# A change to a kernel

A Trainium2 kernel in raw Bass. Each change is traced through the code before it is run; then its result is given, and at the end why.

## The inputs

From the reference program:

~~~python
D_MODEL = 1024
BATCH = 1
SEQ = 1024
DEPTH = 1
DEC_BATCH = 8
DEC_SEQ = 16
PAST_LEN = 512
CHUNK = 64
QUERY_BLOCK = CHUNK
N_HEADS = 8
HEAD_DIM = 64
ATT_WIDTH = N_HEADS * HEAD_DIM
N_IDX_HEADS = 8
IDX_DIM = 64
MAX_TOPK = 256
D_RNN = D_MODEL
N_RNN_BLOCKS = 8
RNN_BLOCK = D_RNN // N_RNN_BLOCKS
CONV_WIDTH = 4
LRU_C = 8.0
N_GROUPS = 4
EXPERTS_PER_GROUP = 4
N_EXPERTS = N_GROUPS * EXPERTS_PER_GROUP
TOP_K_EXPERTS = 2
D_EXPERT = 256
ROPE_THETA = 10000.0
LN_EPS = 1e-5
DN_ALPHA = (2.0 * DEPTH) ** 0.25
DN_BETA = (8.0 * DEPTH) ** -0.25
SPLITS = (ATT_WIDTH, ATT_WIDTH, ATT_WIDTH, N_IDX_HEADS * IDX_DIM, IDX_DIM, N_IDX_HEADS,
          D_RNN, D_RNN, D_MODEL, D_MODEL)
D_IN_PROJ = int(sum(SPLITS))
SPLIT_POINTS = tuple(int(v) for v in np.cumsum(SPLITS)[:-1])
kernel_name = 'hybrid_dsa_rglru_hmoe_stream'
~~~

The reference program's inputs, by name, type and shape:

~~~text
x_prompt: float32 [1, 1024, 1024]
x_sample: float32 [8, 16, 1024]
cache_k: float32 [1, 8, 512, 8, 64]
cache_v: float32 [1, 8, 512, 8, 64]
cache_k_idx: float32 [1, 8, 512, 64]
state_conv: float32 [1, 8, 3, 1024]
state_h: float32 [1, 8, 1024]
w_in: float32 [1, 1024, 6216]
conv_w: float32 [1, 4, 1024]
conv_b: float32 [1, 1024]
w_rg_a: float32 [1, 8, 128, 128]
b_rg_a: float32 [1, 1024]
w_rg_x: float32 [1, 8, 128, 128]
b_rg_x: float32 [1, 1024]
lru_lambda: float32 [1, 1024]
w_branch_attn: float32 [1, 512, 1024]
w_branch_rnn: float32 [1, 1024, 1024]
w_out: float32 [1, 1024, 1024]
ln1_g: float32 [1, 1024]
ln1_b: float32 [1, 1024]
w_router_group: float32 [1, 1024, 4]
b_router_group: float32 [1, 4]
w_router_expert: float32 [1, 1024, 16]
b_router_expert: float32 [1, 16]
w_gate_up: float32 [1, 16, 1024, 512]
w_down: float32 [1, 16, 256, 1024]
ln2_g: float32 [1, 1024]
ln2_b: float32 [1, 1024]
~~~

## The kernel

This version passes the check below. Parts that the changes do not touch are left out, as marked.

~~~python
import numpy as np
import concourse.bass as bass
from concourse import mybir
D = 1024
KB = D // 128
PROMPT, BATCH_S, SEQ_S, PAST = 1024, 8, 16, 512
TP = PROMPT // 128
TOK = PROMPT + BATCH_S * SEQ_S
TT = TOK // 128
H, HD = 8, 64
CHUNK = 64
LS = PAST + SEQ_S
LK = PAST + 128
NSEL_P, NSEL_S = 256, LS // 4
RB, RC = 3, TOK // 3
E, DE = 16, 256
MS = 192
MR = MS // 2
MT_MAX = TOK // MS
ALPHA = 2.0 ** 0.25
EPS = 1e-5
BIG = 1e30
COL = dict(q=0, k=512, v=1024, qi=1536, ki=2048, xr=2120, gr=3144, ga=4168, gb=5192)
ZIN = 6216
CHUNKS = [("qi", 1536, 256), ("qi", 1792, 256), ("kw", 2048, 72), ("q", 0, 256), ("q", 256, 256),
          ("k", 512, 256), ("k", 768, 256), ("v", 1024, 256), ("v", 1280, 256)]
NCH = len(CHUNKS)
NV = 40
def host_constants():
    half = HD // 2
    freqs = (np.float32(10000.0) ** (-np.arange(half, dtype=np.float32) / np.float32(half))).astype(np.float32)
    pos = np.concatenate([np.arange(PROMPT), PAST + np.tile(np.arange(SEQ_S), BATCH_S)]).astype(np.float32)
# ... lines 33 to 41 left out
    misc = np.concatenate([ident, same_q, of_batch, np.tile(prio[None], (128, 1)), eps], axis=1)
# ... lines 43 to 45 left out
def build(nc, I, O):
    f32, f32r, bf16, i32 = mybir.dt.float32, mybir.dt.float32r, mybir.dt.bfloat16, mybir.dt.int32
    ALU, ACT, AX = mybir.AluOpType, mybir.ActivationFunctionType, mybir.AxisListType
    def sb(name, shape, at, dt=f32):
        return nc.alloc_sbuf_tensor_at(name, shape, dt, offset=at)
    sem_names = {}
    def sem(name):
        sem_names[name] = nc.alloc_semaphore(name)
        return sem_names[name]
    def wait(eng, s, v):
        if not isinstance(v, int) or v > 0:
            eng.wait_ge(s, v)
    A0 = 16512
    at = [A0]
    def small(name, shape, dt=f32, size=4):
        n = size
        for s in shape[1:]:
            n *= s
        t = sb(name, shape, at[0], dt)
        at[0] += (n + 31) // 32 * 32
        return t
    ROPE = small("rope", [128, TT, 128])
    MISC = small("misc", [128, 128 + 128 + 8 + 20 + 1])
    IDB = small("ident_bf16", [128, 128], bf16, 2)
    RBM = small("same_query_of_batch_bf16", [128, BATCH_S, 128], bf16, 2)
    JUNK = sb("compare_out", [128, 1024], at[0] - 2048, bf16)
    VEC = small("channel_vectors", [128, KB, NV])
    HB = small("half_gate_biases", [128, KB, 2])
    SPV = small("lru_rate", [128, KB, 8])
    WI = small("index_head_weights", [128, TT, H])
    RBIAS = small("router_bias", [128, 20])
    THR = small("threshold_bits", [128, 7], i32)
    CAND = small("candidate_bits", [128, 7], i32)
    KEEP = small("kept_bits", [128, 7], i32)
    CNT = small("counts", [128, 7])
    MX = small("row_max", [128, 8 * H + BATCH_S])
    NMX = small("minus_row_max", [128, 8 * H + BATCH_S])
    SUMS = small("row_sum", [128, 8 * H + BATCH_S])
    RSUM = small("inverse_row_sum", [128, 8 * H + BATCH_S])
    RTT = small("rope_tmp", [128, 256])
    A1 = at[0]
    IDENT = MISC[:, 0:128]
    SAMEQ = MISC[:, 128:256]
    OFB = MISC[:, 256:264]
    PRIO = MISC[:, 264:284]
    XHo = A1
    XLo = XHo + 36864
    R2 = XLo + 36864
# ... lines 94 to 96 left out
    R6 = R5 + 4 * (4224 + LK) + 2 * LK + 1024
    END = 229344
    XH = sb("x_hi", [128, KB, TOK], XHo, f32r)
    XL = sb("x_lo", [128, KB, TOK], XLo, f32r)
    XIN = sb("x_in", [128, 3, D], R2)
    QT = sb("q_T", [128, 4, TOK], R2)
    KT = sb("k_T", [128, 4, TOK], R2 + 18432)
    QIT = sb("qi_T", [128, 4, TOK], R3)
    V = sb("v", [128, TT, 512], R3)
    KIT = sb("ki_T", [128, TOK], R4)
    QDB = sb("q_sample_pairs", [128, BATCH_S, 4, 32], R4)
# ... lines 108 to 112 left out
    SC = sb("scores", [128, o + LK], R5)
    BDEC = sb("mask_sample_bf16", [128, LK], R5 + 4 * (o + LK), bf16)
    B01 = sb("mask_tiles_0_1", [128, 256], R5 + 4 * (o + LK) + 2 * LK)
    WRAW = sb("w_raw", [128, 2, 4, 256], R6)
    WH = sb("w_hi", [128, 2, KB, 256], R6 + 8192, f32r)
    WL = sb("w_lo", [128, 2, KB, 256], R6 + 8192 + 16384, f32r)
    Z = sb("z", [128, 2, 256], R6 + 40960)
    ROT = sb("roped", [128, 2, 256], R6 + 43008)
    assert R6 + 45056 <= END, (R6 + 45056, END)
    b = R2
    KW = CHUNKS[2][2]
    KWT = sb("index_key_and_weights_T", [KW, TOK], b)
    RL = sb("relu_dots", [128, 4, 512], b)
    QDI = sb("qi_sample", [128, BATCH_S, H, SEQ_S], b + 8192)
    WQ = sb("w_query", [128, BATCH_S, 128], b + 12288)
    KIC = sb("ki_cache", [128, 2, 4, 64], b + 16384)
    KDI = sb("ki_cache_T", [128, 2, 512], b + 18432)
    RLD = sb("relu_dots_sample", [128, 2, LK], b)
    QSEL = sb("wi_spread", [128, 128], b + 32256)
    WCOL = sb("wi_column", [128, BATCH_S], b + 25088)
    VIN = sb("vectors_in", [128, D], b + 25600)
    KIZ = sb("ki_T_below", [128, TOK], b + 25600)
    VTMP = sb("vec_tmp", [128, 10, KB], b + 30720)
    OWN = sb("own_new_keys", [128, 2, 128], b + 31232)
    AH = sb("attn_hi", [128, 4, TOK], R6, f32r)
    AL = sb("attn_lo", [128, 4, TOK], R2, f32r)
    P = sb("p", [128, 3, 1024], R6 + 18432)
    PT = sb("p_T", [128, 2, 1024], R6 + 18432 + 12288)
    ON = sb("attn_out", [128, 512], R6 + 18432 + 20480)
    KC = sb("k_cache", [128, 2, 4, 512], R5)
    VC = sb("v_cache", [128, 2, 4, 512], R6 + 18432)
    KTD = sb("k_cache_T", [128, 2, 4, 512], R3)
    PD = sb("p_sample", [128, 2, LK], R6 + 18432 + 16384)
    PTD = sb("p_sample_T", [128, 5, 128], R6 + 18432 + 16384 + 5120)
    OD = sb("attn_out_sample", [128, 2, 128], R6 + 18432 + 16384 + 7680)
    QZ = [sb(f"q_padded_{i}", [128, H, 128], a) for i, a in enumerate((R6 + 40960, A0))]
    assert R6 + 18432 + 16384 + 8704 <= END
    RING = END - 12288 - 32
    RRAW = sb("ring_raw", [128, 2, 4, 128], RING)
    RHI = sb("ring_hi", [128, 2, 4, 128], RING + 4096, f32r)
    RLO = sb("ring_lo", [128, 2, 4, 128], RING + 8192, f32r)
    MERG = sb("merged", [128, KB, TOK], R2 + 18432)
    GS = sb("sigmoid_out", [128, 2, TOK], R6)
    GL = sb("sigmoid_in", [128, 2, TOK], R2 + 55296)
    GA_D = nc.dram_tensor("gate_a_sigmoid", (KB, 128, TOK), f32, kind="Internal").ap()
    SG = sb("sigmoid", [128, TOK], A0)
    M2 = R2 + 18432 + 36864
    RNN = sb("rnn", [128, KB, TOK], M2)
    RNL = sb("rnn_lo", [128, KB, TOK], M2, f32r)
    W0 = M2 + 36864
    XP = sb("conv_in", [128, 3 + PROMPT + BATCH_S * 19], W0)
    ACC = sb("conv_acc", [128, 3 + PROMPT + BATCH_S * 19], W0 + 4736)
    TI = sb("gate_i", [128, TOK], W0 + 2 * 4736)
    SQ = sb("a_squared", [128, TOK], W0 + 2 * 4736 + 4608)
    assert W0 + 2 * 4736 + 2 * 4608 <= RING, (W0 + 2 * 4736 + 2 * 4608, RING)
    WRG = sb("w_rg", [128, 2, 128], W0 + 2 * 4736 + 2 * 4608)
    OUTC = sb("conv_and_h_out", [128, KB, 36], A1 - 1152)
    OUTR = sb("conv_and_h_rows", [36, D], R2 + 4608)
    XC = sb("conv_out", [128, TOK], R2)
    TA = sb("gate_a", [128, TOK], R2 + 4608)
    AA = sb("decay", [128, TOK], R2 + 9216)
    HH = sb("hidden", [128, TOK], R2 + 13824)
    RNH0 = sb("rnn_hi_0", [128, 4, TOK], R2, f32r)
    RNH1 = sb("rnn_hi_1", [128, 4, TOK], W0, f32r)
    MH = sb("merged_hi", [128, KB, TOK], XHo, f32r)
    ML = sb("merged_lo", [128, KB, TOK], R2 + 18432, f32r)
    YACC = sb("y", [128, TT, D], XLo)
    WC = 256
    NWC = D // WC
    X1T = sb("x1_T", [128, KB, TOK], R2 + 18432)
    LGT = sb("logits_T", [20, TOK], R2 + 8704)
    LNP = sb("ln_params", [128, 4, D], M2)
    C0 = M2 + 16384
    RLG = sb("router", [128, KB, 20], C0)
    LG = sb("logits", [128, TT, 20], C0 + 640)
    G4 = sb("g4", [128, 6, TT, 4], C0 + 1376)
    G16 = sb("g16", [128, 8, TT, E], C0 + 2240)
    G1 = sb("g1", [128, 12, TT], C0 + 6848)
    BEFORE = sb("earlier_tokens", [128, 128], A0)
    ONES = sb("ones", [128, 128], A0 + 512)
    ST = sb("ln_stats", [128, TT, 54], A0 + 1024)
    SLOTF = sb("slot_f32", [128, 2, TT], A0 + 2976)
    SLOT = sb("slot", [128, 2, TT], A0 + 3072, i32)
    EOFF = sb("expert_offset", [128, 2, E], A0 + 3168)
    NMAXF = sb("largest_expert_f32", [128, 1], A0 + 3296)
    NMAX = sb("largest_expert", [128, 1], A0 + 3328, i32)
    M3 = C0 + 9216
    WG = [sb(f"w_gate_up_{i}", [128, KB, 2 * DE], a) for i, a in enumerate((M3, XHo))]
    WD = [sb(f"w_down_{i}", [128, 2, D], M3 + 16384 + 8192 * i) for i in range(2)]
    assert M3 + 16384 + 8192 * 2 <= END
    WOH = sb("w_out_hi", [128, 2, KB, WC], M3, f32r)
    WOL = sb("w_out_lo", [128, 2, KB, WC], M3 + 16384, f32r)
    WOR = [sb(f"w_out_raw_{i}", [128, KB, WC], a) for i, a in enumerate((XLo + 7 * 4096, M3 + 32768))]
    assert M3 + 32768 + 8192 <= END
    XG = sb("expert_rows", [MR, 2, 2, D], R2)
    XGT = sb("expert_rows_T", [128, 2, KB, MS], R2 + 18432)
    YE = sb("expert_out", [MR, 2, 2, D], R2 + 30720)
    HE = sb("expert_hidden", [128, 2, 2, MS], R2 + 47104)
    SE = sb("expert_silu", [128, 2, 2, MS], R2 + 50176)
    assert R2 + 50176 + 3072 <= M2
    ZERO = sb("zeros", [MR, 256], A1 - 1024)
    YG = sb("gathered_expert_out", [128, 4, 2, D], XHo)
    XS = nc.dram_tensor("x1_by_expert", (E * TOK, D), f32, kind="Internal").ap()
    YS = nc.dram_tensor("y_by_expert", (E * TOK, D), f32, kind="Internal").ap()
    XS_1, YS_1 = [a[0:E * MS, :].rearrange("(e h p) d -> e p h d", e=E, h=2) for a in (XS, YS)]
    XS_N, YS_N = [a[E * MS:, :].rearrange("(e j h p) d -> e j p h d", e=E, j=MT_MAX - 1, h=2) for a in (XS, YS)]
    WG_D = I["w_gate_up"].rearrange("e (k p) n -> e p k n", p=128)
    WD_D = I["w_down"].rearrange("e (k p) n -> e p k n", p=128)
    PS = nc.alloc_psum_tensor("psum", [128, 8, 512], f32)
# ... lines 222 to 249 left out
    s_kout = [sem(f"kout{i}") for i in range(2)]
    s_lnp = sem("lnp")
    s_max = sem("max")
    s_mhi = sem("mhi")
    s_st = sem("states_stored")
# ... lines 255 to 258 left out
    s_mxp = sem("w_out_products")
    s_oc = sem("oc")
    s_on = sem("on")
    s_or = sem("or")
# ... lines 263 to 276 left out
    s_rlo = sem("rlo")
    s_rnh = sem("rnh")
    s_rot = sem("rot")
    s_rraw = [sem(f"rraw{i}") for i in range(2)]
# ... lines 281 to 283 left out
    s_set = sem("set")
    s_setup = sem("setup")
    s_sp = sem("sp")
# ... lines 287 to 301 left out
    s_qz = sem("queries_padded")
# ... lines 303 to 316 left out
    s_za = sem("za")
    s_zev = sem("zev")
    s_zt = sem("zt")
    s_ztev = sem("ztev")
# ... lines 321 to 323 left out
    s_zero = sem("zeros_set")
    s_x1p = sem("x1_transposed")
    s_x1t = sem("x1_T_stored")
    s_ln = sem("ln_centred")
    s_lgp = sem("router_products")
    s_lgt = sem("logits_T_stored")
    s_lgr = sem("logits_turned")
    s_cnt = sem("expert_choices_ready")
    s_pos = sem("positions_ready")
    s_slot = sem("slots_ready")
# ... lines 334 to 356 left out
    def w_cols(w, k0, nk, c0):
        return w.rearrange("(k p) n -> p k n", p=128)[:, k0:k0 + nk, c0:c0 + 128]
    pieces = []
    for n in range(KB):
        pieces += [w_cols(I["w_in"], 0, 4, COL["ga"] + 128 * n), w_cols(I["w_in"], 4, 4, COL["ga"] + 128 * n)]
    BA_0 = len(pieces)
# ... lines 363 to 372 left out
    NPIECE = len(pieces)
    blocks = []
# ... lines 375 to 383 left out
    def bank_of(i, c):
        return PS[:, 3 * (i % 2) + c, 0:RC]
    def storing(gi):
        return CHUNKS[gi // TT][0] in ("k", "kw")
    def stores_before(gi, parity):
        return len([x for x in range(gi) if storing(x) and x % 2 == parity])
    def turned(gi):
        return len([x for x in range(gi + 1) if CHUNKS[x // TT][0] != "v"])
    NG = TT * NCH
    NTURN = turned(NG - 1)
    B_GI = 3 * TT
    UNITS = [(t, k0, min(512, 128 * (t + 1) - k0)) for t in range(2, TP) for k0 in range(0, 128 * (t + 1), 512)]
    DOTS = [(t, k0, n, h) for (t, k0, n) in UNITS for h in range(H)]
    ND = len(DOTS)
    XT0 = 2 * TT
    DVE_SPLITS = 4
    reader = {"ga": "act", "ba": "dve", "xr": "act", "gr": "act", "gb": "act", "br": "dve"}
    def piece_done(p):
        i = max(i for i, b in enumerate(blocks) if b[2] <= p)
        if p == blocks[i][2] + blocks[i][3] - 1:
            return s_set, 3 * (i + 1)
        return s_rused, len([1 for _, _, p0, n in blocks for q in range(p0, p0 + n - 1) if q <= p])
    def reads_until(i, eng):
        return len([b for b in blocks[:i + 1] if reader[b[0]] == eng])
    def mm3(out, ah, al, bh, bl, first, last):
        nc.tensor.matmul(out, ah, bh, start=first, stop=False)
        nc.tensor.matmul(out, al, bh, start=False, stop=False)
        return nc.tensor.matmul(out, ah, bl, start=False, stop=last)
    def wk(name):
        return I["w_in"].rearrange("(k p) n -> p k n", p=128)
    def x_rows(t):
        return I["x_prompt"][128 * t:128 * t + 128, :] if t < TP else I["x_sample"]
    def of(ap, e):
        return ap[e] if isinstance(e, int) else ap[bass.ds(e, 1)].rearrange("o p k n -> (o p) k n")
    def overflowing(eng):
        return eng.value_load(NMAX[0:1, 0:1], min_val=0, max_val=TOK) > MS
    def route(dve, v, link):
        def bc(x, n):
            return x.unsqueeze(2).broadcast_to([128, TT, n])
        def first_max(x, mx, tmp, tm, hot, prio, n):
            link(v.tensor_reduce(mx, x, AX.X, ALU.max))
            link(v.tensor_tensor(tmp, x, bc(mx, n), ALU.is_equal))
            link(v.tensor_tensor(tmp, tmp, prio.unsqueeze(1).broadcast_to([128, TT, n]), ALU.mult))
            link(v.tensor_reduce(tm, tmp, AX.X, ALU.max))
            link(v.tensor_tensor(hot, tmp, bc(tm, n), ALU.is_equal))
        lg, le = LG[:, :, 0:4], LG[:, :, 4:20]
        first_max(lg, G1[:, 0, :], G4[:, 3, :, :], G1[:, 1, :], G4[:, 0, :, :], PRIO[:, 16:20], 4)
        v.tensor_tensor(G4[:, 1, :, :], lg, bc(G1[:, 0, :], 4), ALU.subtract).then_inc(s_rdif, 1)
        dve.wait_ge(s_rtx, 1)
        link(v.tensor_reduce(G1[:, 2, :], G4[:, 2, :, :], AX.X, ALU.add))
        link(v.reciprocal(G1[:, 3, :], G1[:, 2, :]))
        link(v.tensor_scalar(G4[:, 3, :, :], G4[:, 0, :, :], 1.0, BIG, ALU.subtract, ALU.mult))
        lm = G16[:, 0, :, :]
        for q in range(4):
            v.tensor_tensor(lm[:, :, 4 * q:4 * q + 4], le[:, :, 4 * q:4 * q + 4],
                            G4[:, 3, :, q:q + 1].broadcast_to([128, TT, 4]), ALU.add)
        link(v.tensor_copy(G1[:, 11, :], G1[:, 3, :]))
        first_max(lm, G1[:, 6, :], G16[:, 1, :, :], G1[:, 7, :], G16[:, 2, :, :], PRIO[:, 0:16], 16)
        link(v.scalar_tensor_tensor(lm, G16[:, 2, :, :], -3.0 * BIG, lm, ALU.mult, ALU.add))
        first_max(lm, G1[:, 8, :], G16[:, 3, :, :], G1[:, 7, :], G16[:, 4, :, :], PRIO[:, 0:16], 16)
        v.tensor_tensor(G1[:, 4, :], G1[:, 8, :], G1[:, 6, :], ALU.subtract).then_inc(s_rdif, 1)
        dve.wait_ge(s_rtx, 2)
        link(v.tensor_scalar(G1[:, 9, :], G1[:, 5, :], 1.0, None, ALU.add))
        link(v.reciprocal(G1[:, 9, :], G1[:, 9, :]))
        link(v.tensor_tensor(G1[:, 9, :], G1[:, 9, :], G1[:, 3, :], ALU.mult))
        link(v.tensor_tensor(G1[:, 10, :], G1[:, 9, :], G1[:, 5, :], ALU.mult))
        hot, before = (G16[:, 2, :, :], G16[:, 4, :, :]), G16[:, 6, :, :]
        link(v.tensor_tensor(G16[:, 5, :, :], hot[0], hot[1], ALU.add))
        link(v.memset(before[:, 0, :], 0.0))
        for t in range(1, TT):
            link(v.tensor_tensor(before[:, t, :], before[:, t - 1, :], G16[:, 5, t - 1, :], ALU.add))
        v.tensor_tensor(G16[:, 7, 0, :], before[:, TT - 1, :], G16[:, 5, TT - 1, :], ALU.add).then_inc(s_cnt, 1)
        dve.wait_ge(s_pos, 1)
        pos = PS[:, 5, 0:TT * E].rearrange("p (t e) -> p t e", e=E)
        v.tensor_tensor(G16[:, 0, :, :], pos, EOFF[:, 0, :].unsqueeze(1).broadcast_to([128, TT, E]), ALU.add)
        link(v.tensor_scalar(G16[:, 3, :, :], pos, float(MS), None, ALU.is_ge))
        link(v.tensor_tensor(G16[:, 3, :, :], G16[:, 3, :, :], EOFF[:, 1, :].unsqueeze(1).broadcast_to([128, TT, E]),
                             ALU.mult))
        link(v.tensor_tensor(G16[:, 0, :, :], G16[:, 0, :, :], G16[:, 3, :, :], ALU.add))
        for c in range(2):
            link(v.tensor_tensor(G16[:, 1, :, :], G16[:, 0, :, :], hot[c], ALU.mult))
            link(v.tensor_reduce(SLOTF[:, c, :], G16[:, 1, :, :], AX.X, ALU.add))
        link(v.tensor_reduce(NMAXF[:, :], PS[:, 5, TT * E:TT * E + E], AX.X, ALU.max))
        v.tensor_copy(NMAX[:, :], NMAXF[:, :])
        v.tensor_copy(SLOT[:, :, :], SLOTF[:, :, :]).then_inc(s_slot, 1)
    with nc.Block() as block:
        @block.sync
        def _(sp):
# ... lines 472 to 474 left out
            def load_chunk(c):
                for half in range(2):
                    wait(sp, s_wl, 2 * (c - 1) + half + 1)
                    c0, w = CHUNKS[c][1:]
                    sp.dma_start(WRAW[:, half, :, 0:w],
                                 I["w_in"].rearrange("(k p) n -> p k n", p=128)[:, 4 * half:4 * half + 4, c0:c0 + w]
                                 ).then_inc(s_wraw[half], 16)
            for t in range(TT):
                wait(sp, s_xps, 2 * (t - 2))
                sp.dma_start(XIN[:, t % 3, :], x_rows(t)).then_inc(s_xin[t % 3], 16)
                if t == 2:
# ... lines 486 to 491 left out
                    sp.dma_start(RBIAS[:, 0:4], I["b_router_group"].broadcast_to([128, 4])).then_inc(s_const, 16)
                    sp.dma_start(RBIAS[:, 4:20], I["b_router_expert"].broadcast_to([128, 16])).then_inc(s_const, 16)
            load_chunk(1)
            for c, (name, c0, w) in enumerate(CHUNKS):
# ... lines 496 to 502 left out
                for t in range(TT):
                    gi = TT * c + t
                    if storing(gi):
# ... lines 506 to 509 left out
                        else:
                            dst = O["new_k_idx_prompt"][128 * t:128 * t + 128, :] if t < TP else O["new_k_idx_sample"]
                        sp.dma_start(dst, ROT[:, gi % 2, 0:(256 if name == "k" else 64)]).then_inc(s_kout[gi % 2], 16)
                if c == 3:
                    for b_ in range(2, BATCH_S):
# ... lines 515 to 517 left out
                        sp.wait_ge(s_kit, b_ - 1)
                        sp.dma_start(KIC[:, b_ % 2, :, :],
                                     I["cache_k_idx"][b_].rearrange("(j p) d -> p j d", p=128)).then_inc(s_kic[b_ % 2], 16)
            for t in range(TT):
                sp.wait_ge(s_zev, TT * (NCH - 1) + t + 1)
                dst = O["new_v_prompt"][128 * t:128 * t + 128, :] if t < TP else O["new_v_sample"]
                sp.dma_start(dst, V[:, t, :]).then_inc(s_vout, 16)
            def load_piece(p_):
                wait(sp, s_rlo, p_ - 1)
                sp.dma_start(RRAW[:, p_ % 2, :, :], pieces[p_]).then_inc(s_rraw[p_ % 2], 16)
            def store_gate(n):
                sp.wait_ge(s_ablk, n + 1)
                sp.dma_start(GA_D[n], GS[:, n % 2, :]).then_inc(s_gst[n % 2], 16)
            sp.wait_ge(s_za, NG)
            for i in range(2):
                sp.wait_ge(s_kout[i], 16 * stores_before(NG, i))
            for p_ in range(BA_0):
                load_piece(p_)
                if p_ >= 3 and p_ % 2:
                    store_gate((p_ - 3) // 2)
            store_gate(KB - 1)
            sp.wait_ge(s_zero, 1)
            for e in range(E):
                for h in range(2):
                    sp.dma_start(XS_1[e][:, h, :].rearrange("p (a b) -> p a b", b=256),
                                 ZERO[:, :].unsqueeze(1).broadcast_to([MR, D // 256, 256])).then_inc(s_fill, 16)
            sp.wait_ge(s_vout, 16 * TT)
            def load_keys(b_):
                wait(sp, s_kct, 4 * (b_ - 1))
                sp.dma_start(KC[:, b_ % 2, :, :], I["cache_k"][b_].rearrange("(j p) c -> p j c", p=128)
                             ).then_inc(s_kc[b_ % 2], 16)
# ... lines 549 to 558 left out
            for p_ in range(BA_0, NPIECE):
# ... lines 560 to 566 left out
                if R_0 <= p_ < M2_0 and (p_ - R_0) % 4 == 1:
# ... lines 568 to 570 left out
                    sp.dma_start(WRG[:, 1, :], I["w_rg_x"][n]).then_inc(s_wrg, 16)
            sp.wait_ge(s_set, 3 * (bidx["gb", KB - 1] + 1))
            def load_w_out(c):
                for q in range(2):
                    sp.dma_start(WOR[c > 0][:, 4 * q:4 * q + 4, :],
                                 I["w_out"].rearrange("(k p) n -> p k n", p=128)[:, 4 * q:4 * q + 4, WC * c:WC * c + WC]
                                 ).then_inc(s_wor[c > 0], 16)
            load_w_out(0)
            for t in range(TT - 2):
                sp.dma_start(YACC[:, t, :], x_rows(t)).then_inc(s_xres[0], 16)
            sp.wait_ge(s_set, 3 * len(blocks))
            load_w_out(1)
            for t in range(TT - 2, TT):
                sp.wait_ge(s_wol, 2)
                sp.dma_start(YACC[:, t, :], x_rows(t)).then_inc(s_xres[1], 16)
            sp.wait_ge(s_vblk, 2 * KB)
            sp.dma_start(BEFORE[:, :], I["c_before"]).then_inc(s_lnp, 16)
            with nc.allow_non_contiguous_dma(reason="router weights have short rows"):
                for c_, name, w in ((0, "w_router_group", 4), (4, "w_router_expert", 16)):
                    sp.dma_start(RLG[:, :, c_:c_ + w], I[name].rearrange("(k p) n -> p k n", p=128)).then_inc(s_lnp, 16)
            for j, name in enumerate(("ln1_g", "ln1_b", "ln2_g", "ln2_b")):
                sp.dma_start(LNP[:, j, :], I[name].broadcast_to([128, D])).then_inc(s_lnp, 16)
            for c in range(2, NWC):
                sp.wait_ge(s_wol, 2 * c)
                load_w_out(c)
            sp.wait_ge(s_mxp, TT * NWC)
            for e in range(2):
                sp.dma_start(WG[e][:, :, :], WG_D[e]).then_inc(s_gl[e], 16)
                sp.dma_start(WD[e][:, :, :], WD_D[e]).then_inc(s_dl[e], 16)
            sp.wait_ge(s_or, 2)
            for name, r0, n in (("new_conv_prompt", 0, 3), ("new_conv_sample", 3, 24), ("new_h_prompt", 27, 1),
                                ("new_h_sample", 28, 8)):
                sp.dma_start(O[name], OUTR[r0:r0 + n, :]).then_inc(s_st, 16)
            sp.wait_ge(s_st, 16 * 4)
            sp.wait_ge(s_slot, 1)
            with sp.If(overflowing(sp)):
                sp.wait_ge(s_zero, 2)
                with sp.Fori(0, E) as e:
                    for j in range(MT_MAX - 1):
                        for h in range(2):
# ... lines 611 to 615 left out
            def expert_dma(i, par, last):
                e = 2 * i + par
                if not last:
                    sp.wait_ge(s_gu, e + 1)
                    sp.dma_start(WG[par][:, :, :], of(WG_D, e + 2)).then_inc(s_gl[par], 16)
                    sp.wait_ge(s_xt, 4 * e + 4)
                    sp.dma_start(XG[:, par, :, :], of(XS_1, e + 2)).then_inc(s_xgl[par], 16)
                    sp.wait_ge(s_dn, 4 * e + 4)
                    sp.dma_start(WD[par][:, :, :], of(WD_D, e + 2)).then_inc(s_dl[par], 16)
                sp.wait_ge(s_ye, 4 * e + 4)
                sp.dma_start(of(YS_1, e), YE[:, par, :, :]).then_inc(s_yst[par], 16)
# ... lines 627 to 655 left out
        def _(pool):
            g = nc.gpsimd
            step = [0]
            def link(ins):
                step[0] += 1
                ins.then_inc(s_pool, 1)
                pool.wait_ge(s_pool, step[0])
            def low_chunk(c, half):
                w = CHUNKS[c][2]
                pool.wait_ge(s_wh, 2 * c + half + 1)
                ks = slice(4 * half, 4 * half + 4)
                g.tensor_tensor(WL[:, c % 2, ks, 0:w], WRAW[:, half, :, 0:w],
                                WH[:, c % 2, ks, 0:w].bitcast(f32), ALU.subtract).then_inc(s_wl, 1)
# ... lines 669 to 673 left out
            for c, (name, c0, w) in enumerate(CHUNKS):
                nh = 1 if name == "kw" else 4
                for t in range(TT):
# ... lines 677 to 682 left out
                    if gi == 0:
                        pool.wait_ge(s_const, 16 * 10)
                    pool.wait_ge(s_zev, gi + 1)
                    wait(pool, s_rot, gi)
                    wait(pool, s_zt, gi - 1)
                    if stores_before(gi, s):
                        pool.wait_ge(s_kout[s], 16 * stores_before(gi, s))
                    z = Z[:, s, 0:64 * nh].rearrange("p (h d) -> p h d", h=nh)
                    r = ROT[:, s, 0:64 * nh].rearrange("p (h d) -> p h d", h=nh)
# ... lines 692 to 700 left out
                    else:
                        g.tensor_tensor(r, r, tmp, ALU.add).then_inc(s_rot, 1)
            def split_piece(p_):
                pool.wait_ge(s_rraw[p_ % 2], 16 * (p_ // 2 + 1))
                if p_ >= 2:
                    pool.wait_ge(*piece_done(p_ - 2))
                link(g.tensor_copy(RHI[:, p_ % 2, :, :], RRAW[:, p_ % 2, :, :]))
                g.tensor_tensor(RLO[:, p_ % 2, :, :], RRAW[:, p_ % 2, :, :],
                                RHI[:, p_ % 2, :, :].bitcast(f32), ALU.subtract).then_inc(s_rlo, 1)
            for p_ in range(BA_0):
                split_piece(p_)
            pool.wait_ge(s_set, 3 * KB)
            g.memset(ZERO[:, :], 0.0).then_inc(s_zero, 1)
            for i in range(2):
                link(g.memset(QZ[i][:, :, :], 0.0))
            for t in range(TP):
                wait(pool, s_qk, H * (t - 1))
                for r in range(2):
                    rs = slice(64 * r, 64 * r + 64)
                    last = g.tensor_copy(QZ[t % 2][rs, :, :].rearrange("p (k r) n -> p k r n", r=2)[:, :, r, :],
                                         QT[rs, :, 128 * t:128 * t + 128])
                last.then_inc(s_qz, 1)
            pool.wait_ge(s_dotr, BATCH_S)
            for p_ in range(BA_0, NPIECE):
                split_piece(p_)
            pool.wait_ge(s_mxp, 1)
            for c in range(1, NWC):
                for q in range(2):
                    ks = slice(4 * q, 4 * q + 4)
                    pool.wait_ge(s_woh, 2 * c + q + 1)
                    g.tensor_tensor(WOL[:, c % 2, ks, :], WOR[1][:, ks, :], WOH[:, c % 2, ks, :].bitcast(f32),
                                    ALU.subtract).then_inc(s_wol, 1)
            pool.wait_ge(s_slot, 1)
            with pool.If(overflowing(pool)):
                pool.wait_ge(s_st, 16 * 4)
                g.memset(XG[:, 0, 0, :], 0.0).then_inc(s_zero, 1)
                pool.wait_ge(s_of, 16 * E * (MT_MAX - 1) * 2)
            pool.wait_ge(s_fill, 16 * 2 * E)
            for t in range(TT):
                for c in range(2):
                    g.indirect_dma_start(XS, bass.IndirectOffsetOnAxis(SLOT[:, c, t:t + 1], 0), YACC[:, t, :], None
                                         ).then_inc(s_scat, 16)
            for i in range(2):
                pool.wait_ge(s_yst[i], 16 * (E // 2))
            def gather(ys):
                for i in range(TT + 2):
                    if i < TT:
                        wait(pool, s_comb, i - 3)
                        for c in range(2):
                            g.indirect_dma_start(YG[:, i % 4, c, :], None, ys,
                                                 bass.IndirectOffsetOnAxis(SLOT[:, c, i:i + 1], 0)).then_inc(s_yg[i % 4], 16)
                    if i >= 2:
                        t = i - 2
                        pool.wait_ge(s_alpha, TT + t + 1)
                        g.tensor_tensor(YACC[:, t, :], YACC[:, t, :], YG[:, t % 4, 0, :], ALU.add).then_inc(s_first, 1)
            n_max = pool.value_load(NMAX[0:1, 0:1], min_val=0, max_val=TOK)
# ... lines 757 to 762 left out
        def _(pe):
# ... lines 764 to 781 left out
            def transpose_group(gi):
                j = turned(gi)
                pe.wait_ge(s_rot, gi + 1)
                wait(pe, s_ztev, j - 2)
                for k in range(1 if CHUNKS[gi // TT][0] == "kw" else 2):
                    last = tr(PS[:, 4 + (j - 1) % 2, 128 * k:128 * k + 128], ROT[:, gi % 2, 128 * k:128 * k + 128], IDENT)
                last.then_inc(s_zt, 1)
# ... lines 789 to 894 left out
            def turn_out(t):
                pe.wait_ge(s_on, t + 1)
                for k in range(4):
                    last = tr(PS[:, 7, 128 * k:128 * k + 128], ON[:, 128 * k:128 * k + 128], IDENT)
                last.then_inc(s_ot, 1)
# ... lines 900 to 987 left out
            last.then_inc(s_oc, 1)
            def turn_x1(t):
                pe.wait_ge(s_x1, t + 1)
                for hf in range(2):
                    j = 2 * t + hf
                    wait(pe, s_x1t, j - 1)
                    for k in range(4):
                        kk = 4 * hf + k
                        last = tr(PS[:, 4 + j % 2, 128 * k:128 * k + 128], YACC[:, t, 128 * kk:128 * kk + 128], IDENT)
                    last.then_inc(s_x1p, 1)
            def router(c):
                pe.wait_ge(s_x1t, 6 * (c + 1))
                wait(pe, s_lgt, c - 1)
                if c == 0:
                    pe.wait_ge(s_or, 2)
                for k in range(KB):
                    last = mm(PS[0:20, 6 + c % 2, 0:RC], RLG[:, k, :], X1T[:, k, RC * c:RC * c + RC],
                              start=k == 0, stop=k == KB - 1)
                last.then_inc(s_lgp, 1)
            for c in range(NWC):
                for t in range(TT):
# ... lines 1009 to 1011 left out
                    for k in range(KB):
# ... lines 1013 to 1016 left out
                        last = mm3(PS[:, j % 4, 0:WC], MH[:, k, ts], ML[:, k, ts], WOH[:, c % 2, k, :],
                                   WOL[:, c % 2, k, :], k == 0, k == KB - 1)
                    last.then_inc(s_mxp, 1)
            for t in range(TT):
                turn_x1(t)
                if t in (3, 6):
                    router(t // 3 - 1)
            router(RB - 1)
            pe.wait_ge(s_lgt, RB)
            for t in range(TT):
                last = tr(PS[:, 6, 20 * t:20 * t + 20], LGT[:, 128 * t:128 * t + 128], IDENT[0:20, 0:20])
            last.then_inc(s_lgr, 1)
            pe.wait_ge(s_cnt, 1)
            mm(PS[:, 5, 0:TT * E], BEFORE[:, :], G16[:, 5, :, :].rearrange("p t e -> p (t e)"), start=True, stop=False)
            mm(PS[:, 5, 0:TT * E], ONES[:, :], G16[:, 6, :, :].rearrange("p t e -> p (t e)"), start=False, stop=True)
            mm(PS[:, 5, TT * E:TT * E + E], ONES[:, :], G16[:, 7, 0, :], start=True, stop=True).then_inc(s_pos, 1)
            def turn(i, par):
                e = 2 * i + par
                pe.wait_ge(s_xgl[par], 16 * i + 16)
                for q in range(4):
                    wait(pe, s_xgt, 4 * e + q - 1)
                    for k in range(2):
                        for h in range(2):
                            c = MS * k + MR * h
                            last = tr(PS[:, 4 + q % 2, c:c + MR],
                                      XG[:, par, h, 128 * (2 * q + k):128 * (2 * q + k) + 128], IDENT[0:MR, 0:MR])
                    last.then_inc(s_xt, 1)
            def gate_up(wg, xgt, bank):
                for m in range(4):
                    for k in range(KB):
                        last = mm(PS[:, bank + m // 2, MS * (m % 2):MS * (m % 2) + MS], wg[:, k, 128 * m:128 * m + 128],
                                  xgt[:, k, :], start=k == 0, stop=k == KB - 1)
                    yield m, last
# ... lines 1050 to 1101 left out
        def _(act):
            a_ = nc.scalar.activation
            step = [0]
            def link(ins):
                step[0] += 1
                ins.then_inc(s_act, 1)
                act.wait_ge(s_act, step[0])
            def high_chunk(c, half):
                w, ks = CHUNKS[c][2], slice(4 * half, 4 * half + 4)
                act.wait_ge(s_wraw[half], 16 * (c + 1))
                wait(act, s_za, TT * (c - 1))
                a_(WH[:, c % 2, ks, 0:w], WRAW[:, half, :, 0:w], ACT.Copy).then_inc(s_wh, 1)
# ... lines 1114 to 1271 left out
            def high_w_out(c):
                for q in range(2):
                    ks = slice(4 * q, 4 * q + 4)
                    act.wait_ge(s_wor[c > 0], 32 * max(c, 1))
                    if c == 0:
                        act.wait_ge(s_set, 3 * len(blocks))
                    wait(act, s_mxp, TT * (c - 1))
                    a_(WOH[:, c % 2, ks, :], WOR[c > 0][:, ks, :], ACT.Copy).then_inc(s_woh, 1)
            for i, (kind, n, p0, np_) in list(enumerate(blocks))[KB:]:
# ... lines 1281 to 1333 left out
                if kind == "gb" and n == KB - 1:
                    for k in range(KB):
# ... lines 1336 to 1338 left out
                        if k == 0:
                            act.wait_ge(s_set, 3 * i + 3)
                        a_(MH[:, k, :], MERG[:, k, :], ACT.Copy).then_inc(s_mhi, 1)
            act.wait_ge(s_oc, 1)
            for hf in range(2):
                a_(OUTR[:, 512 * hf:512 * hf + 512], PS[0:36, 6 + hf, :], ACT.Copy).then_inc(s_or, 1)
            for c in range(1, NWC):
                high_w_out(c)
            def store_logits(c):
                act.wait_ge(s_lgp, c + 1)
                a_(LGT[:, RC * c:RC * c + RC], PS[0:20, 6 + c % 2, 0:RC], ACT.Copy).then_inc(s_lgt, 1)
            def deviation(t):
                act.wait_ge(s_var, t + 1)
                a_(ST[:, t, 50:51], ST[:, t, 49:50], ACT.Sqrt, bias=MISC[:, 284:285]).then_inc(s_std, 1)
            for t in range(3):
                deviation(t)
            for j in range(2 * TT):
                t, hf = divmod(j, 2)
                if hf == 0 and t + 3 < TT:
                    deviation(t + 3)
                act.wait_ge(s_x1p, j + 1)
                if j == 0:
                    act.wait_ge(s_mxp, TT * NWC)
                a_(X1T[:, 4 * hf:4 * hf + 4, 128 * t:128 * t + 128],
                   PS[:, 4 + j % 2, :].rearrange("p (k n) -> p k n", k=4), ACT.Copy).then_inc(s_x1t, 1)
                if j in (9, 15):
                    store_logits(j // 6 - 1)
            store_logits(RB - 1)
            act.wait_ge(s_rdif, 1)
            a_(G4[:, 2, :, :], G4[:, 1, :, :], ACT.Exp).then_inc(s_rtx, 1)
            act.wait_ge(s_rdif, 2)
            a_(G1[:, 5, :], G1[:, 4, :], ACT.Exp).then_inc(s_rtx, 1)
            act.wait_ge(s_slot, 1)
            def store_turned_rows(i, par):
                e = 2 * i + par
                for q in range(4):
                    act.wait_ge(s_xt, 4 * e + q + 1)
                    if q == 0:
                        wait(act, s_gu, e - 1)
                    a_(XGT[:, par, 2 * q:2 * q + 2, :], PS[:, 4 + q % 2, 0:2 * MS].rearrange("p (k n) -> p k n", k=2),
                       ACT.Copy).then_inc(s_xgt, 1)
            def expert_silu(i, par, last_one=False):
                e = 2 * i + par
                act.wait_ge(s_gg, e + 1)
                wait(act, s_he, e - 1)
                a_(SE[:, par, :, :], PS[:, 2 * par, 0:2 * MS].rearrange("p (k n) -> p k n", k=2),
                   ACT.Silu).then_inc(s_silu, 1)
                if not last_one:
                    store_turned_rows(i + par, 1 - par)
# ... lines 1388 to 1421 left out
        def _(dve):
            v = nc.vector
            step = [0]
            def link(ins):
                step[0] += 1
                ins.then_inc(s_dve, 1)
                dve.wait_ge(s_dve, step[0])
# ... lines 1429 to 1438 left out
            T_ = lambda j: VTMP[:, j, :]
# ... lines 1440 to 1459 left out
            def low_chunk(c):
                w = CHUNKS[c][2]
                for half in range(2):
                    ks = slice(4 * half, 4 * half + 4)
                    dve.wait_ge(s_wh, 2 * c + half + 1)
                    v.tensor_tensor(WL[:, c % 2, ks, 0:w], WRAW[:, half, :, 0:w], WH[:, c % 2, ks, 0:w].bitcast(f32),
                                    ALU.subtract).then_inc(s_wl, 1)
# ... lines 1467 to 1505 left out
            def count():
                for j, (t, o_, n, c0_) in enumerate(tiles):
                    if j >= 2:
                        dve.wait_ge(s_dve, step[0] - 1)
                    out = PS[:, 6:8, :].rearrange("p a b -> p (a b)") if j % 2 else JUNK
                    v.tensor_scalar(out[:, 0:n], SC[:, o_:o_ + n], CAND[:, j:j + 1].bitcast(f32), c0_, ALU.is_ge,
                                    ALU.add, accum_out=CNT[:, j:j + 1]).then_inc(s_dve, 1)
                    step[0] += 1
                dve.wait_ge(s_dve, step[0])
# ... lines 1515 to 1673 left out
            def block_stats(j):
                c, t = divmod(j, TT)
                dve.wait_ge(s_mix, j + 1)
                return v.bn_stats(ST[:, t, 6 * c:6 * c + 6], YACC[:, t, WC * c:WC * c + WC])
            def finish_norm(t):
                y = YACC[:, t, :]
                dve.wait_ge(s_std, t + 1)
                v.reciprocal(ST[:, t, 51:52], ST[:, t, 50:51])
                link(v.scalar_tensor_tensor(y, y, ST[:, t, 48:49], LNP[:, 0, :], ALU.subtract, ALU.mult))
                v.scalar_tensor_tensor(y, y, ST[:, t, 51:52], LNP[:, 1, :], ALU.mult, ALU.add).then_inc(s_x1, 1)
            for c in range(NWC):
                for t in range(TT):
                    j = TT * c + t
                    dve.wait_ge(s_mxp, j + 1)
                    if j == TT - 2:
                        dve.wait_ge(s_xres[1], 16 * 2)
# ... lines 1690 to 1695 left out
                    if t == 0:
                        block_stats(j - 1)
                        dve.wait_ge(s_lnp, 16 * 7)
                    link(block_stats(j))
                    v.bn_aggr(ST[:, t, 48:50], ST[:, t, 0:6 * NWC]).then_inc(s_var, 1)
                    dve.wait_ge(s_var, t + 1)
                    if t >= 1:
                        finish_norm(t - 1)
            finish_norm(TT - 1)
            dve.wait_ge(s_lgr, 1)
            link(v.tensor_tensor(LG[:, :, :], PS[:, 6, 0:20 * TT].rearrange("p (t n) -> p t n", n=20),
                                 RBIAS[:, :].unsqueeze(1).broadcast_to([128, TT, 20]), ALU.add))
            route(dve, v, link)
            dve.wait_ge(s_slot, 1)
            def expert_hidden(i, par):
                e = 2 * i + par
                dve.wait_ge(s_gu, e + 1)
                dve.wait_ge(s_silu, e + 1)
                wait(dve, s_dn, 4 * e - 4)
                v.tensor_tensor(HE[:, par, :, :], PS[:, 2 * par + 1, 0:2 * MS].rearrange("p (k n) -> p k n", k=2),
                                SE[:, par, :, :], ALU.mult).then_inc(s_he, 1)
                for j in range(4):
                    h, nn = divmod(j, 2)
                    dve.wait_ge(s_dn, 4 * e + j + 1)
                    if j == 0:
                        wait(dve, s_yst[par], 16 * i)
                    v.tensor_copy(YE[:, par, h, 512 * nn:512 * nn + 512], PS[0:MR, 6 + j % 2, :]).then_inc(s_ye, 1)
# ... lines 1723 to 1748 left out
_DEPTH_FREE = {
# ... lines 1750 to 1756 left out
_OUTPUTS = [
# ... lines 1758 to 1764 left out
def kernel(**inputs):
# ... lines 1766 to 1768 left out
    arrays, I, O = {}, {}, {}
    data = {k: np.ascontiguousarray(np.asarray(inputs[k]).reshape(s)) for k, s in _DEPTH_FREE.items()}
    data.update(host_constants())
    for name, a in data.items():
        arrays["in_" + name] = a
        I[name] = nc.dram_tensor("in_" + name, a.shape, mybir.dt.from_np(a.dtype), kind="ExternalInput").ap()
    for name, shape, _ in _OUTPUTS:
        O[name] = nc.dram_tensor("out_" + name, shape, mybir.dt.float32, kind="ExternalOutput").ap()
# ... lines 1777 to 1780 left out
~~~

## The check

Each version is built for the chip and then run in the instruction-level simulator with its race detector on. The run must end, and the outputs must be finite and agree with the reference within bounds. A version can fail by a data race, a semaphore race, a deadlock, NaN or inf, wrong values, a read of memory that it has not written, or a refusal by the build. The simulator fills memory that was never written with NaN and refuses most reads of bytes that still belong to an earlier tile.

## Change 1, to the kernel above

~~~diff
--- before.py
+++ after.py
@@ -145,9 +145,10 @@
     PD = sb("p_sample", [128, 2, LK], R6 + 18432 + 16384)
     PTD = sb("p_sample_T", [128, 5, 128], R6 + 18432 + 16384 + 5120)
     OD = sb("attn_out_sample", [128, 2, 128], R6 + 18432 + 16384 + 7680)
-    QZ = [sb(f"q_padded_{i}", [128, H, 128], a) for i, a in enumerate((R6 + 40960, A0))]
+    QZ = [sb(f"q_padded_{i}", [128, H, 128], a) for i, a in enumerate((A0, R6 + 40960))]
     assert R6 + 18432 + 16384 + 8704 <= END
-    RING = END - 12288 - 32
+    RING = R6 + 32768
+    assert RING + 12288 <= END
     RRAW = sb("ring_raw", [128, 2, 4, 128], RING)
     RHI = sb("ring_hi", [128, 2, 4, 128], RING + 4096, f32r)
     RLO = sb("ring_lo", [128, 2, 4, 128], RING + 8192, f32r)
@@ -167,7 +168,7 @@
     assert W0 + 2 * 4736 + 2 * 4608 <= RING, (W0 + 2 * 4736 + 2 * 4608, RING)
     WRG = sb("w_rg", [128, 2, 128], W0 + 2 * 4736 + 2 * 4608)
     OUTC = sb("conv_and_h_out", [128, KB, 36], A1 - 1152)
-    OUTR = sb("conv_and_h_rows", [36, D], R2 + 4608)
+    OUTR = sb("conv_and_h_rows", [36, D], R2)
     XC = sb("conv_out", [128, TOK], R2)
     TA = sb("gate_a", [128, TOK], R2 + 4608)
     AA = sb("decay", [128, TOK], R2 + 9216)
@@ -179,11 +180,10 @@
     YACC = sb("y", [128, TT, D], XLo)
     WC = 256
     NWC = D // WC
-    X1T = sb("x1_T", [128, KB, TOK], R2 + 18432)
-    LGT = sb("logits_T", [20, TOK], R2 + 8704)
+    X1T = sb("x1_T", [128, 3, KB, 128], R2)
+    RLG = sb("router", [128, KB, 128], R2 + 12288)
     LNP = sb("ln_params", [128, 4, D], M2)
     C0 = M2 + 16384
-    RLG = sb("router", [128, KB, 20], C0)
     LG = sb("logits", [128, TT, 20], C0 + 640)
     G4 = sb("g4", [128, 6, TT, 4], C0 + 1376)
     G16 = sb("g16", [128, 8, TT, E], C0 + 2240)
@@ -326,8 +326,7 @@
     s_x1t = sem("x1_T_stored")
     s_ln = sem("ln_centred")
     s_lgp = sem("router_products")
-    s_lgt = sem("logits_T_stored")
-    s_lgr = sem("logits_turned")
+    s_lg = sem("logits_ready")
     s_cnt = sem("expert_choices_ready")
     s_pos = sem("positions_ready")
     s_slot = sem("slots_ready")
@@ -518,20 +517,21 @@
                         sp.wait_ge(s_kit, b_ - 1)
                         sp.dma_start(KIC[:, b_ % 2, :, :],
                                      I["cache_k_idx"][b_].rearrange("(j p) d -> p j d", p=128)).then_inc(s_kic[b_ % 2], 16)
+            def load_piece(p_):
+                wait(sp, s_rlo, p_ - 1)
+                sp.dma_start(RRAW[:, p_ % 2, :, :], pieces[p_]).then_inc(s_rraw[p_ % 2], 16)
+            sp.wait_ge(s_za, TT * (NCH - 1))
+            for i in range(2):
+                sp.wait_ge(s_kout[i], 16 * stores_before(NG, i))
+                load_piece(i)
             for t in range(TT):
                 sp.wait_ge(s_zev, TT * (NCH - 1) + t + 1)
                 dst = O["new_v_prompt"][128 * t:128 * t + 128, :] if t < TP else O["new_v_sample"]
                 sp.dma_start(dst, V[:, t, :]).then_inc(s_vout, 16)
-            def load_piece(p_):
-                wait(sp, s_rlo, p_ - 1)
-                sp.dma_start(RRAW[:, p_ % 2, :, :], pieces[p_]).then_inc(s_rraw[p_ % 2], 16)
             def store_gate(n):
                 sp.wait_ge(s_ablk, n + 1)
                 sp.dma_start(GA_D[n], GS[:, n % 2, :]).then_inc(s_gst[n % 2], 16)
-            sp.wait_ge(s_za, NG)
-            for i in range(2):
-                sp.wait_ge(s_kout[i], 16 * stores_before(NG, i))
-            for p_ in range(BA_0):
+            for p_ in range(2, BA_0):
                 load_piece(p_)
                 if p_ >= 3 and p_ % 2:
                     store_gate((p_ - 3) // 2)
@@ -585,6 +585,7 @@
                 sp.dma_start(YACC[:, t, :], x_rows(t)).then_inc(s_xres[1], 16)
             sp.wait_ge(s_vblk, 2 * KB)
             sp.dma_start(BEFORE[:, :], I["c_before"]).then_inc(s_lnp, 16)
+            sp.wait_ge(s_zero, 2)
             with nc.allow_non_contiguous_dma(reason="router weights have short rows"):
                 for c_, name, w in ((0, "w_router_group", 4), (4, "w_router_expert", 16)):
                     sp.dma_start(RLG[:, :, c_:c_ + w], I[name].rearrange("(k p) n -> p k n", p=128)).then_inc(s_lnp, 16)
@@ -593,18 +594,17 @@
             for c in range(2, NWC):
                 sp.wait_ge(s_wol, 2 * c)
                 load_w_out(c)
+            sp.wait_ge(s_or, 2)
+            for name, r0, n in (("new_conv_prompt", 0, 3), ("new_conv_sample", 3, 24), ("new_h_prompt", 27, 1),
+                                ("new_h_sample", 28, 8)):
+                sp.dma_start(O[name], OUTR[r0:r0 + n, :]).then_inc(s_st, 16)
             sp.wait_ge(s_mxp, TT * NWC)
             for e in range(2):
                 sp.dma_start(WG[e][:, :, :], WG_D[e]).then_inc(s_gl[e], 16)
                 sp.dma_start(WD[e][:, :, :], WD_D[e]).then_inc(s_dl[e], 16)
-            sp.wait_ge(s_or, 2)
-            for name, r0, n in (("new_conv_prompt", 0, 3), ("new_conv_sample", 3, 24), ("new_h_prompt", 27, 1),
-                                ("new_h_sample", 28, 8)):
-                sp.dma_start(O[name], OUTR[r0:r0 + n, :]).then_inc(s_st, 16)
-            sp.wait_ge(s_st, 16 * 4)
             sp.wait_ge(s_slot, 1)
             with sp.If(overflowing(sp)):
-                sp.wait_ge(s_zero, 2)
+                sp.wait_ge(s_zero, 3)
                 with sp.Fori(0, E) as e:
                     for j in range(MT_MAX - 1):
                         for h in range(2):
@@ -707,22 +707,32 @@
                 link(g.tensor_copy(RHI[:, p_ % 2, :, :], RRAW[:, p_ % 2, :, :]))
                 g.tensor_tensor(RLO[:, p_ % 2, :, :], RRAW[:, p_ % 2, :, :],
                                 RHI[:, p_ % 2, :, :].bitcast(f32), ALU.subtract).then_inc(s_rlo, 1)
-            for p_ in range(BA_0):
-                split_piece(p_)
-            pool.wait_ge(s_set, 3 * KB)
-            g.memset(ZERO[:, :], 0.0).then_inc(s_zero, 1)
-            for i in range(2):
+            def clear_queries(i):
                 link(g.memset(QZ[i][:, :, :], 0.0))
-            for t in range(TP):
+            def pad_queries(t):
                 wait(pool, s_qk, H * (t - 1))
                 for r in range(2):
                     rs = slice(64 * r, 64 * r + 64)
                     last = g.tensor_copy(QZ[t % 2][rs, :, :].rearrange("p (k r) n -> p k r n", r=2)[:, :, r, :],
                                          QT[rs, :, 128 * t:128 * t + 128])
                 last.then_inc(s_qz, 1)
+                pool.wait_ge(s_qz, t + 1)
+            for p_ in range(BA_0):
+                split_piece(p_)
+                if p_ == 3:
+                    g.memset(ZERO[:, :], 0.0).then_inc(s_zero, 1)
+                    clear_queries(0)
+                    pool.wait_ge(s_ztev, NTURN)
+                    pad_queries(0)
+            pool.wait_ge(s_set, 3 * KB)
+            clear_queries(1)
+            for t in range(1, TP):
+                pad_queries(t)
             pool.wait_ge(s_dotr, BATCH_S)
             for p_ in range(BA_0, NPIECE):
                 split_piece(p_)
+            pool.wait_ge(s_set, 3 * len(blocks))
+            g.memset(RLG[:, :, :], 0.0).then_inc(s_zero, 1)
             pool.wait_ge(s_mxp, 1)
             for c in range(1, NWC):
                 for q in range(2):
@@ -995,14 +1005,14 @@
                         kk = 4 * hf + k
                         last = tr(PS[:, 4 + j % 2, 128 * k:128 * k + 128], YACC[:, t, 128 * kk:128 * kk + 128], IDENT)
                     last.then_inc(s_x1p, 1)
-            def router(c):
-                pe.wait_ge(s_x1t, 6 * (c + 1))
-                wait(pe, s_lgt, c - 1)
-                if c == 0:
+            def router(t):
+                pe.wait_ge(s_x1t, 2 * t + 2)
+                wait(pe, s_lg, t - 1)
+                if t == 0:
                     pe.wait_ge(s_or, 2)
+                    pe.wait_ge(s_lnp, 16 * 7)
                 for k in range(KB):
-                    last = mm(PS[0:20, 6 + c % 2, 0:RC], RLG[:, k, :], X1T[:, k, RC * c:RC * c + RC],
-                              start=k == 0, stop=k == KB - 1)
+                    last = mm(PS[:, 6 + t % 2, 0:128], X1T[:, t % 3, k, :], RLG[:, k, :], start=k == 0, stop=k == KB - 1)
                 last.then_inc(s_lgp, 1)
             for c in range(NWC):
                 for t in range(TT):
@@ -1017,15 +1027,14 @@
                         last = mm3(PS[:, j % 4, 0:WC], MH[:, k, ts], ML[:, k, ts], WOH[:, c % 2, k, :],
                                    WOL[:, c % 2, k, :], k == 0, k == KB - 1)
                     last.then_inc(s_mxp, 1)
-            for t in range(TT):
+                    if c == NWC - 1 and t >= 3:
+                        if t >= 4:
+                            router(t - 4)
+                        turn_x1(t - 3)
+            for t in range(TT - 3, TT):
+                router(t - 1)
                 turn_x1(t)
-                if t in (3, 6):
-                    router(t // 3 - 1)
-            router(RB - 1)
-            pe.wait_ge(s_lgt, RB)
-            for t in range(TT):
-                last = tr(PS[:, 6, 20 * t:20 * t + 20], LGT[:, 128 * t:128 * t + 128], IDENT[0:20, 0:20])
-            last.then_inc(s_lgr, 1)
+            router(TT - 1)
             pe.wait_ge(s_cnt, 1)
             mm(PS[:, 5, 0:TT * E], BEFORE[:, :], G16[:, 5, :, :].rearrange("p t e -> p (t e)"), start=True, stop=False)
             mm(PS[:, 5, 0:TT * E], ONES[:, :], G16[:, 6, :, :].rearrange("p t e -> p (t e)"), start=False, stop=True)
@@ -1344,9 +1353,6 @@
                 a_(OUTR[:, 512 * hf:512 * hf + 512], PS[0:36, 6 + hf, :], ACT.Copy).then_inc(s_or, 1)
             for c in range(1, NWC):
                 high_w_out(c)
-            def store_logits(c):
-                act.wait_ge(s_lgp, c + 1)
-                a_(LGT[:, RC * c:RC * c + RC], PS[0:20, 6 + c % 2, 0:RC], ACT.Copy).then_inc(s_lgt, 1)
             def deviation(t):
                 act.wait_ge(s_var, t + 1)
                 a_(ST[:, t, 50:51], ST[:, t, 49:50], ACT.Sqrt, bias=MISC[:, 284:285]).then_inc(s_std, 1)
@@ -1358,12 +1364,11 @@
                     deviation(t + 3)
                 act.wait_ge(s_x1p, j + 1)
                 if j == 0:
-                    act.wait_ge(s_mxp, TT * NWC)
-                a_(X1T[:, 4 * hf:4 * hf + 4, 128 * t:128 * t + 128],
+                    act.wait_ge(s_st, 16 * 4)
+                if hf == 0:
+                    wait(act, s_lgp, t - 2)
+                a_(X1T[:, t % 3, 4 * hf:4 * hf + 4, :],
                    PS[:, 4 + j % 2, :].rearrange("p (k n) -> p k n", k=4), ACT.Copy).then_inc(s_x1t, 1)
-                if j in (9, 15):
-                    store_logits(j // 6 - 1)
-            store_logits(RB - 1)
             act.wait_ge(s_rdif, 1)
             a_(G4[:, 2, :, :], G4[:, 1, :, :], ACT.Exp).then_inc(s_rtx, 1)
             act.wait_ge(s_rdif, 2)
@@ -1702,9 +1707,10 @@
                     if t >= 1:
                         finish_norm(t - 1)
             finish_norm(TT - 1)
-            dve.wait_ge(s_lgr, 1)
-            link(v.tensor_tensor(LG[:, :, :], PS[:, 6, 0:20 * TT].rearrange("p (t n) -> p t n", n=20),
-                                 RBIAS[:, :].unsqueeze(1).broadcast_to([128, TT, 20]), ALU.add))
+            for t in range(TT):
+                dve.wait_ge(s_lgp, t + 1)
+                v.tensor_tensor(LG[:, t, :], PS[:, 6 + t % 2, 0:20], RBIAS[:, :], ALU.add).then_inc(s_lg, 1)
+            dve.wait_ge(s_lg, TT)
             route(dve, v, link)
             dve.wait_ge(s_slot, 1)
             def expert_hidden(i, par):
~~~

### Trace

1. Hunks in order.
- `QZ` addresses swap: slot 0 at A0, slot 1 at R6+40960. `RING` becomes R6+32768.
- `OUTR` moves to R2.
- `X1T` becomes a three-slot ring at R2, and `RLG` widens to 128 columns at R2+12288. `LGT` goes.
- `s_lgt` and `s_lgr` go; `s_lg` arrives.
- SP loads ring pieces 0 and 1 earlier, waits `s_zero` 2 before the router weights, and stores `OUTR` earlier.
- The overflow wait becomes `s_zero` 3.
- Pool clears and pads query tile 0 after piece 3, and memsets `RLG`.
- PE `router(t)` runs per token tile, for tiles 0 to 4 inside the last w_out column and for the rest after it, on banks 6 and 7.
- ACT drops `store_logits` and gains waits on `s_st` and `s_lgp`.
- DVE adds router biases tile by tile and increments `s_lg`.

2. Does the ring still fit? The small tensors add up to 12352 bytes, so A1 = 16512+12352 = 28864 and R2 = A1+73728 = 102592. R3 to R5 are set in lines left out, but the kept assertion `R6 + 45056 <= END` is the same bound as `RING + 12288 <= END`. It closes, since 32768+12288 = 45056.

3. Do the earlier ring loads hit live weights? RRAW and RHI cover R6+32768 to R6+40960, which is `WL` slot 1 (WL starts at R6+24576, 8192 bytes a slot). Chunks 0 to 8 alternate slots, so the final chunk 8 uses slot 0 and chunk 7 uses slot 1. `sp.wait_ge(s_za, TT * (NCH - 1))` is 72, the end of chunk 7 by PE's count. RLO covers `Z` and `ROT`, whose last rotations belong to chunk 6. The `s_kout[i]` waits cover the stores from ROT. The PE code that places the final transposes is partly left out (lines 789 on), so their position relative to 72 stays unsettled. No printed line shows a conflict.

4. Are the query buffers free? QZ is 8*128*4 = 4096 bytes, and slot 0 lies over `ROPE` (4608 bytes). Pool's own rotations come before `clear_queries(0)`, whose memset is linked. `pool.wait_ge(s_ztev, NTURN)` covers the QT that pad_queries(0) reads. Slot 1 lies over RLO, and `s_set` 3*KB follows use of the first 16 pieces. The new `s_qz` wait orders each padding. This closes on the printed waits.

5. Are the new R2 tenants disjoint? X1T takes 3*8*128*4 = 12288 bytes and RLG 4096 more, ending at R2+16384, below MERG at R2+18432. OUTR takes the first 4096 bytes. ACT waits `s_st` 64 before the first X1T write, so the stores out of OUTR have landed by then. RLG lies in RNH0's bytes, and the memset follows `s_set` 3*len(blocks). The router DMAs follow `s_zero` 2 and PE waits `s_lnp` 16*7 (one + two + four transfers), so every RLG column is written before it is read.

6. Does SP's new order stall? `s_or` reaches 2 from the OUTR copies, which depend on `s_oc`, not on any later SP line. `s_zero` 2 comes from Pool before its `s_mxp` wait. The loads for c = 2 and 3 wait `s_wol` 4 and 6 as before. No cycle appears here.

7. The interleaved PE loop, with TT = 9 and NWC = 4. In column c = 3 tile t brings `s_mxp` to 28+t. First trip t = 3: `s_mxp` reaches 31, then `turn_x1(0)` waits `s_x1` 1. DVE does `finish_norm(0)` in its trip t = 1, after `s_mxp` 29, with `s_std` 1 from `deviation(0)`. That is met.

8. Could ACT block the turning? Before storing j = 0 it runs `deviation(3)`, which needs `s_var` 4 and so `s_mxp` 31; that is already issued. At t = 4 PE issues count 32, then `router(0)` waits `s_x1t` 2, met by ACT's j = 0 and 1. Its `s_lg` wait has value -1 and the helper skips it. `deviation(4)` needs `s_mxp` 32, also issued. No stall.

9. Trip t = 5: `s_mxp` reaches 33. `router(1)` waits `s_x1t` 4, and its `s_lg` value is 0, skipped. `turn_x1(2)` proceeds. ACT's `deviation(5)` needs `s_var` 6, hence 33, which is available.

10. Trip t = 6: `s_mxp` reaches 34 and `router(2)` begins. `s_x1t` 6 is met. Then `wait(pe, s_lg, t - 1)` with router t = 2 is `s_lg >= 1`. Who makes that increment, and when? The sole incrementer is the new DVE line `v.tensor_tensor(LG[:, t, :], ...).then_inc(s_lg, 1)`. It stands after the whole `for c in range(NWC)` loop and after `finish_norm(TT - 1)`. The name is new, so no unchanged omitted line can increment it.

11. Can DVE reach that line? In c = 3, t = 7 it executes `dve.wait_ge(s_mxp, j + 1)` with j = 34, needing 35. PE makes 35 only in its own trip t = 7, which follows `router(2)` in PE's program. PE's stream is held at its semaphore wait at count 34. DVE needs 35 and then 36 before any `s_lg` increment. Could the matmuls overtake? The Trainium skill's TensorE page says matmuls start and complete in program order and only weight loads are pulled ahead, so the products for t = 7 cannot pass the wait. The two engines wait on each other.

12. The other engines give no way out. ACT comes to `deviation(6)` before storing j = 6 and needs `s_var` 7, which 34 permits; it then waits for `s_x1p` 7 from a `turn_x1(3)` PE never issues. Pool and SP do not increment `s_lg`. SP waits for `s_mxp` 36.

13. Remaining places, briefly: the full-width router product fits one bank (128 fp32), and DVE reads two-dimensional PSUM plus SBUF, one PSUM input, which is legal. Both banks' reuse is guarded by that same `s_lg` wait.

14. Weighing: the cycle PE `s_lg >= 1` against DVE `s_mxp >= 35` depends on constants only and is met on every schedule. The ring overlap with omitted transposes is only an unsettled question and shows no printed fault. The forecast is a hang in the last w_out column, at token tile 6.

Verdict before the run: it deadlocks (chance of passing: 3 in 100).

### Result

The version deadlocked.

~~~text
DeadlockException: Deadlock detected!
simulate(): machine quiescent with 40 timeline(s) still parked — deadlock:
  core 0 I-10593: parked on SemWait { wait: SyncWait { sync_type: semaphore, id: 221, ant_name: Some("logits_ready"), wait_mode: sem_ge_imm, wait_value: Some(1), wait_reg: None }, receive_overhead_ns: 29 }
  core 0 I-13129: parked on SemWait { wait: SyncWait { sync_type: semaphore, id: 217, ant_name: Some("x1_transposed"), wait_mode: sem_ge_imm, wait_value: Some(7), wait_reg: None }, receive_overhead_ns: 4 }
  core 0 I-15564: parked on SemWait { wait: SyncWait { sync_type: semaphore, id: 142, ant_name: Some("w_out_products"), wait_mode: sem_ge_imm, wait_value: Some(35), wait_reg: None }, receive_overhead_ns: 7 }
[cut]
~~~

## Trying a fix

Steps 10 and 11 found it: `logits_ready` at 1 is the wait in `router(2)`, `w_out_products` at 35 is DVE's, and `x1_transposed` at 7 is ACT's from step 12. The message is cut there. Bias additions must run between DVE's last-column trips, preserving PE's interleaving and bank guard.

~~~diff
--- before.py
+++ after.py
@@ -1687,4 +1687,7 @@
                 link(v.scalar_tensor_tensor(y, y, ST[:, t, 48:49], LNP[:, 0, :], ALU.subtract, ALU.mult))
                 v.scalar_tensor_tensor(y, y, ST[:, t, 51:52], LNP[:, 1, :], ALU.mult, ALU.add).then_inc(s_x1, 1)
+            def add_router_bias(t):
+                dve.wait_ge(s_lgp, t + 1)
+                v.tensor_tensor(LG[:, t, :], PS[:, 6 + t % 2, 0:20], RBIAS[:, :], ALU.add).then_inc(s_lg, 1)
             for c in range(NWC):
                 for t in range(TT):
@@ -1707,8 +1710,9 @@
                     if t >= 1:
                         finish_norm(t - 1)
+                    if t >= 5:
+                        add_router_bias(t - 5)
             finish_norm(TT - 1)
-            for t in range(TT):
-                dve.wait_ge(s_lgp, t + 1)
-                v.tensor_tensor(LG[:, t, :], PS[:, 6 + t % 2, 0:20], RBIAS[:, :], ALU.add).then_inc(s_lg, 1)
+            for t in range(TT - 5, TT):
+                add_router_bias(t)
             dve.wait_ge(s_lg, TT)
             route(dve, v, link)
~~~

DVE trip 5 waits for `router(0)`, which PE issues in trip 4, so `s_lg` reaches 1 without count 35. Trips 6 to 8 repeat this one tile later; tiles 4 to 8 follow `finish_norm(8)`, each once. ACT's `deviation(t + 3)` needs only earlier DVE trips. The earlier write to LG, and ring or query overlaps whose last uses are left out, could still hold a hidden race, but the printed waits favour a pass. Chance of passing: 85 in 100.

The patched version passed the check.

The run confirms that the deadlock is gone and shows no hidden race; the patched version was not run on a chip. The patch cures the fault. It keeps PE's interleaving and gives up only DVE's freedom from `s_lgp` waits inside the column. "Bias additions must run between DVE's last-column trips" is too strong: another engine could free the banks, as ACT did before. No hunk was tested alone.

## Why change 1 failed

The rule, from the code: a wait cannot be met by an increment that stands behind a wait for the waiter's own later work. Before the change, `router` ran after PE's product loop, and ACT freed the banks through `s_lgt`, so no product was left for the waiting engine to issue. A chip would hang too (not run): the TensorE page says matmuls start and complete in program order.

The trace in hindsight. Steps 10 and 11 decided it, and step 12 rightly placed ACT's park as a consequence. Recounted: 12352 small bytes, A1 = 28864, R2 = 102592, seven `s_lnp` transfers, and counts 31 to 34 for trips 3 to 6. Step 3 rested on left-out lines for the last transposes against 72; the patched version keeps the change's ring lines, and the simulator raises no race there, which settles nothing about the chip. Step 4 claims too much with "This closes on the printed waits": `SG` also starts at A0, and the lines that use it are left out, so only the passing run speaks for the earlier clearing of query slot 0.

To carry over. When a consumer's product is moved into another engine's running loop, find where the increment that frees its bank stands, and check that the freeing engine can reach it without work the waiting engine issues later.
